# Two-layer conditioned transformer with four-branch gated mixing and feed-forward blocks

A Trainium2 kernel in Tile, and a series of changes to it. Each change is traced through the code, then its result is given.

The kernel keeps the hidden state `h` in SBUF as eight 128-row blocks over 512 columns, 256 latent and 256 context, and runs a feed-forward block, a mixing block and a second feed-forward block in each of two layers. Weights arrive by DMA from `wst` into `raw` tiles, are cut into `hi` and `lo` float32r parts, and `mm3` accumulates three products per block in PSUM. `mixing` runs two attentions, a gated convolution and a Fourier branch, then merges them through gates and projects; `S` is 2 in layer 0 and 1 in layer 1. `spread` interleaves a costed main list with side lists while the code is traced, and so fixes the order in which tiles of one tag are first written. Data dependencies on the tiles, and the limited slots of each tag, order the engines.

## The inputs

The reference program's inputs, by name, type and shape:

~~~text
x: float32 [1, 256, 1024]
c: float32 [1, 1024]
ctx: float32 [1, 256, 1024]
c_ctx: float32 [1024]
ada_w: float32 [2, 1024, 9216]
ada_b: float32 [2, 9216]
norm_g: float32 [2, 3, 1024]
ffn_w1: float32 [2, 2, 1024, 2816]
ffn_w3: float32 [2, 2, 1024, 2816]
ffn_w2: float32 [2, 2, 2816, 1024]
w_in: float32 [2, 1024, 7936]
qk_norm_a: float32 [2, 2, 64]
conv_w: float32 [2, 31, 512]
conv_b: float32 [2, 512]
conv_ln_g: float32 [2, 512]
conv_ln_b: float32 [2, 512]
diff_lam: float32 [2, 4, 64]
diff_subln_g: float32 [2, 128]
w_branch: float32 [2, 4, 512, 1024]
w_out: float32 [2, 1024, 1024]
final_g: float32 [1024]
~~~

## The kernel

This version passes the check below. Parts that the changes do not touch are left out, as marked.

~~~python
import math
from contextlib import ExitStack, nullcontext
import numpy as np
import concourse.bacc as bacc
import concourse.bass as bass
import concourse.tile as tile
from concourse import mybir
from concourse.bass_utils import run_bass_kernel_spmd
F32 = mybir.dt.float32
F32R = mybir.dt.float32r
AF = mybir.ActivationFunctionType
ALU = mybir.AluOpType
AX = mybir.AxisListType
E = mybir.EngineType
PSUM = bass.MemoryType.PSUM
L, D, FF = 2, 1024, 2816
DB, FB = D // 128, FF // 128
T = 256
EPS = 1e-6
A_Q, A_K, A_V, B_A, B_G, C_Q, C_K, C_V, D_U, GATE = (
    0, 512, 640, 768, 1280, 1792, 2304, 2816, 3328, 3840)
TAPS = 31
PAD = 15
LAT, CTX, ALL = slice(0, T), slice(T, 2 * T), slice(0, 2 * T)
N_CHUNKS = L * ((2 * 3 * DB * FB + DB * 62 + 16 * DB + 64) // 8 + 72)
def a_cols(j):
    return np.concatenate([np.arange(64 * j, 64 * j + 64), np.arange(256 + 64 * j, 256 + 64 * j + 64)])
SMALL = {}
# ... lines 29 to 36 left out
N_SMALL = _at + 24
CONSTS = {}
# ... lines 39 to 43 left out
N_CONST = _at
EARLY = CONSTS["cos"][0]
def constants():
    out = np.zeros((128, N_CONST), np.float32)
    def put(name, a):
        o, w = CONSTS[name]
        out[:, o:o + w] = a
# ... lines 51 to 55 left out
    ang = np.tile(np.concatenate([row, row, col, col], axis=1).T, (2, 1))
# ... lines 57 to 70 left out
def lambda_init(l):
    return 0.8 - 0.6 * math.exp(-0.3 * l)
def spread(main, *sides):
    total, at = sum(c for c, _ in main), 0.0
    done = [0] * len(sides)
    for c, step in main:
        step()
        at += c
        for i, side in enumerate(sides):
            upto = min(len(side), int(len(side) * at / total + 1e-6))
            for f in side[done[i]:upto]:
                f()
            done[i] = upto
def stepped(steps, costs):
    return [(c, lambda: next(steps)) for c in costs]
class Chunk:
    def __init__(self, hi, lo):
        self.hi, self.lo = hi, lo
    def __getitem__(self, k):
        return self.hi[:, k], self.lo[:, k]
    def wide(self, k):
        return tuple(t[:, k:k + 4].rearrange("p a b -> p (a b)") for t in (self.hi, self.lo))
class Build:
    def __init__(self, nc, tc, es, d):
        self.nc, self.tc, self.d = nc, tc, d
        self.order = []
        self.after = self.region = None
        pool = lambda name, **kw: es.enter_context(tc.tile_pool(name=name, **kw))
        self.fix = pool("fix", bufs=1)
        self.wp = pool("wp", bufs=3)
        self.tmp = pool("tmp", bufs=2)
        self.ps = pool("ps", bufs=1, space=PSUM)
        self.dram = pool("dram", bufs=1, space=bass.MemoryType.DRAM)
        f = self.fix
        self.small = f.tile([128, N_SMALL], F32, name="small")
        self.const = f.tile([128, EARLY], F32, name="const")
        self.h = f.tile([128, DB, 2 * T], F32, name="h")
        self.nh = f.tile([128, DB, 2 * T], F32R, name="nh")
        self.nl = f.tile([128, DB, 2 * T], F32R, name="nl")
        self.st = f.tile([128, DB, 32], F32, name="st")
        self.mod = [f.tile([128, 72, 2], F32, name=f"mod{l}") for l in range(L)]
        self.lam = [f.tile([128, 4], F32, name=f"lam{l}") for l in range(L)]
        self.eps = f.tile([128, 1], F32, name="eps")
        self.zero = f.tile([128, 1], F32, name="zero")
    def sm(self, *key):
        o, w = SMALL[key if len(key) > 1 else key[0]]
        return self.small[:, o:o + w]
    def cst(self, name):
        o, w = CONSTS[name]
        return self.const[:, o:o + w] if o < EARLY else self.late[:, o - EARLY:o - EARLY + w]
    def temp(self, name, n=512):
        return self.tmp.tile([128, n], F32, tag="t", name=name, bufs=4)
    def held(self, name, n=512):
        return self.tmp.tile([128, n], F32, tag="held", name=name, bufs=2)
    def acc(self, name):
        return self.ps.tile([128, 512], F32, tag="acc", name=name, bufs=2)
    def pair(self, name):
        return self.ps.tile([128, 512], F32, tag="pair", name=name, bufs=2)
    def aux(self, name):
        return self.ps.tile([128, 512], F32, tag="aux", name=name, bufs=4)
    def raw(self, desc, pool=None, tag="raw", bufs=3, soon=True):
        i = len(self.order)
        self.order.append(desc)
        r = (pool or self.wp).tile([128, 1024], F32, tag=tag, name=f"{tag}{i}", bufs=bufs)
        with self.tc.high_priority() if soon else nullcontext():
            self.nc.sync.dma_start(out=r, in_=self.d["wst"][i])
        return r
    def cut(self, r, low="vector", pool=None, bufs=3, into=None):
        i = len(self.order)
        with self.tc.high_priority():
            if into is None:
                hi, lo = ((pool or self.wp).tile([128, 8, 128], F32R, tag=n, name=f"{n}{i}", bufs=bufs) for n in ("hi", "lo"))
# ... lines 143 to 148 left out
    def chunk(self, desc):
        return self.cut(self.raw(desc))
    def columns(self, name, idx, cols):
        return [(name, idx, np.arange(128 * k, 128 * k + 128), cols) for k in range(8)]
    def column(self, name, idx, cols):
        return self.chunk(self.columns(name, idx, cols))
    def mm3(self, out, w, x, start, stop):
        mm = self.nc.tensor.matmul
        mm(out, w[0], x[0], start=start, stop=False)
        mm(out, w[0], x[1], start=False, stop=False)
        mm(out, w[1], x[0], start=False, stop=stop)
    def split(self, hi, lo, src, scale=1.0):
        nc = self.nc
        nc.scalar.activation(out=hi, in_=src, func=AF.Copy, scale=scale)
        if scale == 1.0:
            nc.vector.tensor_tensor(out=lo, in0=src, in1=hi.bitcast(F32), op=ALU.subtract)
        else:
            nc.vector.scalar_tensor_tensor(out=lo, in0=src, scalar=scale, in1=hi.bitcast(F32), op0=ALU.mult,
                                           op1=ALU.subtract)
    def n(self, k, cols):
        return self.nh[:, k, cols], self.nl[:, k, cols]
    def start(self, pool):
# ... lines 171 to 179 left out
        for gi, group in enumerate(groups):
# ... lines 181 to 186 left out
            raw.append(pool.tile([128, DB, 256 * n], F32, name=f"adaraw{gi}"))
# ... lines 188 to 198 left out
        for cols in (LAT, CTX):
            q = pool.tile([128, DB, T], F32, tag="q", name=f"q{cols.start}", bufs=1)
# ... lines 201 to 235 left out
        c = pool.tile([128, 2, D], F32, tag="q", name="condrow", bufs=1)
        nc.sync.dma_start(out=c, in_=d["cond"])
        nc.scalar.activation(out=c, in_=c, func=AF.Silu)
        self.cond = self.dram.tile([128, 2, D], F32, name="cond", tag="cond", bufs=1)
        nc.sync.dma_start(out=self.cond, in_=c)
    def ada(self, l, m, pool):
        nc = self.nc
        raw, st = [], {}
        def load(k):
            raw.append(self.raw([("ada_w", (l,), np.arange(128 * k, 128 * k + 128),
                                  (m * D + 32 * g + (np.arange(DB) * 128)[:, None] + np.arange(32)[None, :]).ravel())
                                 for g in range(4)], pool, "adaraw", DB - 1, False))
        def step(k):
            if k == 0:
                st["ps"] = self.aux(f"ada{l}{m}")
            for g in range(4):
                nc.tensor.matmul(st["ps"][32 * g:32 * g + 32, 0:256], self.st[:, k, :], raw[k][:, 256 * g:256 * g + 256],
                                 start=k == 0, stop=k == DB - 1)
            if k == 0:
                load(DB - 1)
        def end():
            t = self.temp(f"adat{l}{m}", 256)
            nc.vector.transpose(out=t, in_=st["ps"][:, 0:256])
            self.modulated(l, m, t.rearrange("p (b r) -> p b r", r=32)[:, :, 0:2])
        for k in range(DB - 1):
            load(k)
        return [lambda k=k: step(k) for k in range(DB)], end
    def ada_rows(self, l, ms, cond, products):
        nc = self.nc
        nc.sync.dma_start(out=cond, in_=self.cond)
        def step(m, b):
            r = self.raw([("ada_w.T", (l,), m * D + 128 * b + np.arange(128), np.arange(D))])
            for s in range(2):
                nc.vector.scalar_tensor_tensor(out=products[:, s], in0=r, scalar=1.0, in1=cond[:, s], op0=ALU.mult,
                                               op1=ALU.mult, accum_out=self.mod[l][:, m * DB + b, s:s + 1])
            if b == DB - 1:
                self.modulated(l, m, self.mod[l][:, m * DB:(m + 1) * DB, :])
        return [lambda m=m, b=b: step(m, b) for m in ms for b in range(DB)]
# ... lines 274 to 296 left out
    def rstd(self, x, n, count, name, heads=1):
# ... lines 298 to 303 left out
        r = self.tmp.tile([128, 8], F32, tag="rs", name=f"{name}_s", bufs=2)
# ... lines 305 to 307 left out
        w = self.tmp.tile([128, 512], F32, tag="rstd", name=f"{name}_w", bufs=1)
        nc.vector.tensor_copy(out=w[:, 0:n].rearrange("p (m f) -> p m f", m=m),
                              in_=r[:, 0:m].unsqueeze(2).broadcast_to([128, m, n // m]))
        def turn(ps=ps):
            for i in range(nt):
                nc.tensor.transpose(ps[:, 128 * i:128 * i + 128], w[:, 128 * i:128 * i + 128], self.cst("ident"))
            return ps[:, 0:n]
# ... lines 315 to 320 left out
        def mods(b):
            i = 3 * which * DB + b
            return md[:, i + DB, s:s + 1], md[:, i, s:s + 1]
        def start(b):
            t[b] = self.temp(f"nt{b}", T)
            scale, shift = mods(b)
            if b in pooled:
                nc.vector.tensor_tensor(out=t[b], in0=self.h[:, b, cols], in1=r, op=ALU.mult)
                nc.gpsimd.tensor_scalar(out=t[b], in0=t[b], scalar1=scale, scalar2=shift, op0=ALU.mult, op1=ALU.add)
            else:
                nc.vector.scalar_tensor_tensor(out=t[b], in0=self.h[:, b, cols], scalar=scale, in1=r, op0=ALU.mult,
                                               op1=ALU.mult)
        def high(b):
            if b in pooled:
                nc.scalar.activation(out=self.nh[:, b, cols], in_=t[b], func=AF.Copy)
            else:
                nc.scalar.activation(out=self.nh[:, b, cols], in_=t[b], func=AF.Identity, bias=mods(b)[1])
        def low(b):
            hi, lo = self.nh[:, b, cols], self.nl[:, b, cols]
            if b in pooled:
                nc.gpsimd.tensor_tensor(out=lo, in0=t[b], in1=hi.bitcast(F32), op=ALU.subtract)
            else:
                nc.vector.scalar_tensor_tensor(out=lo, in0=t[b], scalar=mods(b)[1], in1=hi.bitcast(F32), op0=ALU.add,
                                               op1=ALU.subtract)
        return start, high, low
    def norm(self, l, which, s, r):
        pooled = (3, 6)
        start, high, low = self.norm_parts(l, which, s, r, pooled)
        def step(i):
            if i - 2 in pooled:
                low(i - 2)
            if i < DB:
                start(i)
            if 0 <= i - 1 < DB:
                high(i - 1)
            if i >= 2 and i - 2 not in pooled:
                low(i - 2)
        return [lambda i=i: step(i) for i in range(DB + 2)]
    def norm_rstd(self, l, which, s):
        return self.rstd(self.ssum[:, (LAT, CTX)[s]], T, D, f"n{l}{which}{s}")
    def park(self, cols):
        self.parked = self.dram.tile([DB, 128, 512], F32, name="parked", tag="parked", bufs=1)
        for b in range(DB):
            self.nc.sync.dma_start(out=self.parked[b, :, cols], in_=self.h[:, b, cols])
    def project(self, l, m, b, block, n, x, w, h0=None, warm=False):
        p = self.acc(f"pr{l}{m}{b}")
        for k in range(n):
            self.mm3(p[:, 0:w], block(b, k), [t[:, 0:w] for t in x(k)], k == 0, k == n - 1)
            if k == n - 1:
                self.epilogue(l, m, b, p, slice(0, w), h0)()
                if warm:
                    t = self.tmp.tile([128, 1], F32, tag="warm", name="warm", bufs=1)
                    self.nc.scalar.activation(out=t, in_=self.ssum[:, 0:1], func=AF.Sqrt)
            if k % 8 == 7 or k == n - 1:
                yield
    def epilogue(self, l, m, b, p, cols, h0=None):
        h = self.h[:, b]
        for s, c in enumerate((LAT, CTX)):
            if cols.start <= c.start < cols.stop:
                self.nc.vector.scalar_tensor_tensor(out=h[:, c], in0=p[:, c], scalar=self.mod[l][:, m * DB + b, s:s + 1],
                                                    in1=(h if h0 is None else h0)[:, c], op0=ALU.mult, op1=ALU.add)
        return self.square(b, cols)
    def close(self, l, m, last, block, n, x, w, h0s, closing, fill=(), fill_end=None, early=0):
        l2, which, first = closing
        two = lambda i: (self.acc, self.pair) if i < 2 else (self.aux, self.aux)
        banks = {b: [p(f"{n}{l}{m}{b}") for p, n in zip(two(i), ("pr", "prc"))] for i, b in enumerate(reversed(last))}
        def product(s, b, k):
            c = (LAT, CTX)[s]
            self.mm3(banks[b][s][:, c], block(b, k), [t[:, c] for t in x(k)], k == 0, k == n - 1)
# ... lines 390 to 413 left out
        if w == T:
            split(2, "gpsimd")
        elif not early:
            split(0, "gpsimd")
        r = turn()
        for f in beside[8:]:
            f()
        steps = self.norm(l2, which, 0, r)
        if w > T:
            adds = {}
            def end(b):
                adds[b] = self.epilogue(l, m, b, banks[b][1], CTX, h0s.get(b))
            if early:
                steps += [lambda i=i: split(i) for i in (0, 1)]
            for i, b in enumerate(last):
                at = max(5 * ((i + 1) * n - early) - 24, 0) // 8
                steps[at:at] = [lambda b=b: end(b)]
# ... lines 431 to 434 left out
            fill_end()
            return
        if not early:
            split(1)
        split(2, "gpsimd")
        self.after = self.context(l2, which)
    def context(self, l, which):
        turn = []
        def norm():
            for f in self.norm(l, which, 1, turn[0]()):
                f()
        return [lambda: turn.append(self.norm_rstd(l, which, 1)), norm]
    def halves(self, banks, widths):
        alone = not self.after
        for part in (LAT, CTX):
            todo = [(i, k) for i, n in enumerate(widths) if n >= part.stop for k in range(DB)]
            for i, k in sorted(todo, key=lambda x: x[1]) if alone else todo:
                self.mm3(banks[i][:, part], self.first[i][k], self.n(k, part), k == 0, k == DB - 1)
                if part is LAT and (i, k) in ((0, 7), (1, 2)) and self.after:
                    self.after.pop(0)()
        self.region.__exit__(None, None, None)
    def ffn_first(self, l, j):
        return [self.columns(n, (l, j), np.arange(128 * i, 128 * i + 128))
                for n, i in (("ffn_w1", 0), ("ffn_w3", 0), ("ffn_w1", 1))]
    def ffn(self, l, j, streams, rounds, closing):
        nc = self.nc
        w = T * len(streams)
        cols = slice(0, w)
        with self.tc.tile_pool(name=f"ffn{l}{j}", bufs=1) as pool:
            gh = pool.tile([128, FB, w], F32R, name="gh")
            gl = pool.tile([128, FB, w], F32R, name="gl")
            spare = lambda i, name, dt: pool.tile([128, 2, D], dt, tag=f"spare{i}", name=name, bufs=1)
            early = self.early
            if not early:
                early = {n: p(n) for n, p in (("p1_0", self.acc), ("p3_0", self.pair), ("p1_1", self.acc))}
                self.halves(list(early.values()), (w, w, w))
            self.early = None
            todo = [(m, k) for m in range(DB) for k in range(FB)]
            chunks = {}
            def column(name, i, key, bank):
                if key in early:
                    return early[key]
                wk = self.column(name, (l, j), np.arange(128 * i, 128 * i + 128))
                p = bank(key)
                for k in range(DB):
                    self.mm3(p[:, cols], wk[k], self.n(k, cols), k == 0, k == DB - 1)
                return p
            def up(i):
                p1 = column("ffn_w1", i, f"p1_{i}", self.acc)
                yield
                p3 = column("ffn_w3", i, f"p3_{i}", self.pair)
                s = self.temp(f"s{i}")
                nc.scalar.activation(out=s[:, cols], in_=p1[:, cols], func=AF.Silu)
                nc.vector.tensor_tensor(out=s[:, cols], in0=s[:, cols], in1=p3[:, cols], op=ALU.mult)
                self.split(gh[:, i, cols], gl[:, i, cols], s[:, cols])
                yield
            def block(m, k):
                c, r = divmod(m * FB + k, 8)
                if c not in chunks:
                    raw = self.raw([("ffn_w2", (l, j), np.arange(128 * k, 128 * k + 128),
                                     np.arange(128 * b, 128 * b + 128)) for b, k in todo[8 * c:8 * c + 8]])
                    at = c - (DB * FB // 8 - 5) if closing else -1
                    chunks[c] = self.cut(raw, into=spare(at, f"w2_{c}", F32R) if at in (0, 1) else None)
                return chunks[c][r]
# ... lines 499 to 525 left out
    def mixing_first(self, l):
        return [self.columns("w_in", (l,), np.arange(c, c + 128)) for c in (A_K, A_V, B_G)]
    def mixing(self, l, closing):
        nc = self.nc
        S = 2 if l == 0 else 1
# ... lines 531 to 533 left out
        with self.tc.tile_pool(name=f"mix{l}", bufs=2) as mp:
            tl = lambda tag, name, bufs, shape=(128, 512), dt=F32: mp.tile(list(shape), dt, tag=tag, name=name,
                                                                            bufs=bufs)
            early = {"ak": self.pair("ak"), "av": self.pair("av"), "bg0": self.acc("bg0")}
            self.late = mp.tile([128, N_CONST - EARLY], F32, name="late", bufs=1)
# ... lines 539 to 543 left out
            def y_tiles(br, i):
                if (br, i) not in y:
                    y[br, i] = (tl("yh", f"yh{br}{i}", 8, (128, w), F32R), tl("yl", f"yl{br}{i}", 8, (128, w), F32R))
                return y[br, i]
            def win(base, n, name, columns=None):
                if name in early:
                    return early[name]
                wk = self.column("w_in", (l,), np.arange(base, base + 128) if columns is None else columns)
                p = self.acc(name)
                for k in range(DB):
                    self.mm3(p[:, 0:n], wk[k], self.n(k, slice(0, n)), k == 0, k == DB - 1)
                return p
            cw = tl("cw", "cw", 1, (128, 4, TAPS))
            nc.vector.tensor_scalar(out=cw, in0=self.sm("conv_w", l).rearrange("p (i k) -> p i k", k=TAPS),
                                    scalar1=0.5, scalar2=None, op0=ALU.mult)
            conv_out = [tl(f"cv{i}", f"cv{i}", 1, (128, S, T)) for i in range(4)]
            pads, half = {}, {}
            def b_gate(i):
                p = win(B_G + 128 * i, w, f"bg{i}")
                half[i] = self.temp(f"bth{i}")
                nc.scalar.activation(out=half[i][:, 0:w], in_=p[:, 0:w], func=AF.Tanh, scale=0.5)
            def b_value(i):
                p = win(B_A + 128 * i, w, f"ba{i}")
                yp = tl("yp", f"yp{i}", 2, (128, S, T + 2 * PAD))
                nc.gpsimd.memset(yp[:, :, 0:PAD], 0.0)
                nc.gpsimd.memset(yp[:, :, PAD + T:], 0.0)
                nc.vector.scalar_tensor_tensor(out=yp[:, :, PAD:PAD + T],
                                               in0=half[i][:, 0:w].rearrange("p (s t) -> p s t", t=T), scalar=1.0,
                                               in1=p[:, 0:w].rearrange("p (s t) -> p s t", t=T),
                                               op0=ALU.add, op1=ALU.mult)
                pads[i] = yp
            def taps(i, k0, k1):
                o, yp = conv_out[i], pads[i]
                for k in range(k0, k1):
                    x, wk = yp[:, :, k:k + T], cw[:, i, k:k + 1]
                    if k == 0:
                        nc.vector.tensor_scalar(out=o, in0=x, scalar1=wk, scalar2=self.sm("conv_b", l)[:, i:i + 1],
                                                op0=ALU.mult, op1=ALU.add)
                    else:
                        nc.vector.scalar_tensor_tensor(out=o, in0=x, scalar=wk, in1=o, op0=ALU.mult, op1=ALU.add)
            cn = {}
            def conv_mean():
                o = [t.rearrange("p s t -> p (s t)") for t in conv_out]
                s = self.temp("cs")
                nc.vector.tensor_tensor(out=s[:, 0:w], in0=o[0], in1=o[1], op=ALU.add)
                for i in (2, 3):
                    nc.vector.tensor_tensor(out=s[:, 0:w], in0=s[:, 0:w], in1=o[i], op=ALU.add)
                ps = self.aux("cmean")
                nc.tensor.matmul(ps[:, 0:w], self.cst("ones"), s[:, 0:w], start=True, stop=True)
                s2 = self.held("cs2")
                for i in range(4):
                    nc.vector.scalar_tensor_tensor(out=o[i], in0=ps[:, 0:w], scalar=-1.0 / 512, in1=o[i],
                                                   op0=ALU.mult, op1=ALU.add)
                    if i == 0:
                        nc.scalar.activation(out=s2[:, 0:w], in_=o[i], func=AF.Square)
                    else:
                        q = self.temp(f"csq{i}")
                        nc.scalar.activation(out=q[:, 0:w], in_=o[i], func=AF.Square)
                        nc.vector.tensor_tensor(out=s2[:, 0:w], in0=s2[:, 0:w], in1=q[:, 0:w], op=ALU.add)
                cn["s2"] = s2
            def conv_rstd():
                cn["r"] = self.rstd(cn["s2"][:, 0:w], w, 512, f"cln{l}")
            def conv_turn():
                cn["r"] = cn["r"]()
            def conv_norm(i):
                o = conv_out[i].rearrange("p s t -> p (s t)")
                nc.vector.tensor_tensor(out=o, in0=o, in1=cn["r"], op=ALU.mult)
                nc.gpsimd.tensor_scalar(out=o, in0=o, scalar1=self.sm("ln_g", l)[:, i:i + 1],
                                        scalar2=self.sm("ln_b", l)[:, i:i + 1], op0=ALU.mult, op1=ALU.add)
                t = self.temp(f"cth{i}")
                nc.scalar.activation(out=t[:, 0:w], in_=o, func=AF.Tanh, scale=0.5)
                nc.vector.scalar_tensor_tensor(out=o, in0=t[:, 0:w], scalar=1.0, in1=o, op0=ALU.add, op1=ALU.mult)
                yh, yl = y_tiles(1, i)
                self.split(yh, yl, o, 0.5)
            fsd, fab = {}, {}
            def f_columns(g):
                p = win(D_U + 128 * g, w, f"du{g}")
                u = self.temp(f"u{g}")
                nc.scalar.activation(out=u[:, 0:w], in_=p[:, 0:w], func=AF.Copy)
                uv = u[:, 0:w].rearrange("p (s e t) -> p s e t", e=2, t=128)
                sd = tl("e", f"sd{g}", 4, (128, S, 2, 128))
                nc.vector.tensor_tensor(out=sd[:, :, 0], in0=uv[:, :, 0], in1=uv[:, :, 1], op=ALU.add)
                nc.vector.tensor_tensor(out=sd[:, :, 1], in0=uv[:, :, 0], in1=uv[:, :, 1], op=ALU.subtract)
                fsd[g] = sd
            def f_channels(g):
                for s in range(S):
                    q = self.aux(f"fa{g}{s}")
                    for e in range(2):
                        nc.tensor.matmul(q[:, 256 * e:256 * e + 256], fsd[g][:, s, e], self.cst("chan"), start=True,
                                         stop=True)
                    a = tl("pt", f"ab{g}{s}", 4, (128, 2, 2, 128))
                    nc.scalar.activation(out=a.rearrange("p e c f -> p (e c f)"), in_=q, func=AF.Copy)
                    fab[g, s] = a
            def f_tokens(g):
                o = self.aux(f"fo{g}")
                for s in range(S):
                    for e, (cn_, sn_) in enumerate((("ce", "se"), ("co", "so"))):
                        v = o[:, 256 * s + 128 * e:256 * s + 128 * e + 128]
                        nc.tensor.matmul(v, fab[g, s][:, e, 0], self.cst(cn_), start=True, stop=False)
                        nc.tensor.matmul(v, fab[g, s][:, e, 1], self.cst(sn_), start=False, stop=True)
                yh, yl = y_tiles(3, g)
                src = o[:, 0:w].rearrange("p (s e r) -> p s r e", s=S, e=2)
                form = lambda a: a.rearrange("p (s r e) -> p s r e", s=S, e=2)
                self.split(form(yh), form(yl), src)
            def rope(t):
                rot = self.temp("rot", T)
                nc.vector.stream_shuffle(out=rot, in_=t[:, LAT], mask=[(i + 16) % 32 for i in range(32)])
                nc.vector.tensor_tensor(out=t[:, LAT], in0=t[:, LAT], in1=self.cst("cos"), op=ALU.mult)
                nc.vector.tensor_tensor(out=rot, in0=rot, in1=self.cst("sin"), op=ALU.mult)
                nc.vector.tensor_tensor(out=t[:, LAT], in0=t[:, LAT], in1=rot, op=ALU.add)
            HALF = ((slice(0, 64), slice(64, 128)), (slice(64, 128), slice(0, 64)))
            def stack_q(t, n, name):
                out = []
                for a, (own, other) in enumerate(HALF):
                    sq = tl("sq", f"{name}{a}", 4, (128, w), F32R)
                    nc.scalar.activation(out=sq[own, 0:n], in_=t[own, 0:n], func=AF.Copy)
                    nc.vector.tensor_tensor(out=sq[other, 0:n], in0=t[own, 0:n], in1=sq[own, 0:n].bitcast(F32),
                                            op=ALU.subtract)
                    out.append(sq)
                return out
            def stack_k(t, name):
                out = []
                for a, (own, other) in enumerate(HALF):
                    kh = tl("kk", f"{name}h{a}", 6, (128, 512), F32R)
                    kl = tl("kk", f"{name}l{a}", 6, (128, 512), F32R)
                    for dst in (own, other):
                        nc.scalar.activation(out=kh[dst], in_=t[own], func=AF.Copy)
                    nc.vector.tensor_tensor(out=kl[own], in0=t[own], in1=kh[own].bitcast(F32), op=ALU.subtract)
                    nc.vector.tensor_copy(out=kl[other], in_=kl[own].bitcast(F32))
                    out.append((kh, kl))
                return out
            def qk_normed(p, n, g, name):
                t, s = self.held(f"{name}t"), self.temp(f"{name}s")
                nc.scalar.activation(out=t[:, 0:n], in_=p[:, 0:n], func=AF.Copy)
                nc.scalar.activation(out=s[:, 0:n], in_=p[:, 0:n], func=AF.Square)
                turn = self.rstd(s[:, 0:n], n, 64, name, 2)
                def finish():
                    nc.vector.scalar_tensor_tensor(out=t[:, 0:n], in0=t[:, 0:n], scalar=g, in1=turn(), op0=ALU.mult,
                                                   op1=ALU.mult)
                    rope(t)
                    return t
                return finish
            def scores(sq, kt, qt, name):
                keys = ALL if qt < 2 else CTX
                nk = keys.stop - keys.start
                qs = slice(128 * qt, 128 * qt + 128)
                p = self.aux(f"s{name}")
                nc.tensor.matmul(p[:, 0:nk], sq[:, qs], kt[0][:, keys], start=True, stop=False)
                nc.tensor.matmul(p[:, 0:nk], sq[:, qs], kt[1][:, keys], start=False, stop=True)
                st = tl("stat", f"st{name}", 4, (128, 2))
                nc.vector.tensor_reduce(out=st[:, 0:1], in_=p[:, 0:nk], axis=AX.X, op=ALU.max, negate=True)
                e = tl("e", f"e{name}", 4)
                nc.scalar.activation(out=e[:, 0:nk], in_=p[:, 0:nk], func=AF.Exp, bias=st[:, 0:1],
                                     accum_out=st[:, 1:2])
                nc.vector.reciprocal(out=st[:, 1:2], in_=st[:, 1:2])
                return e, st, nk
            def scaled(e, nk, by):
                nc.scalar.activation(out=e[:, 0:nk], in_=e[:, 0:nk], func=AF.Copy, scale=by)
            def turned(e, nk, name):
                p = self.aux(f"tp{name}")
                for k in range(nk // 128):
                    nc.tensor.transpose(p[:, 128 * k:128 * k + 128], e[:, 128 * k:128 * k + 128], self.cst("ident"))
                t = tl("pt", f"pt{name}", 4)
                nc.scalar.activation(out=t[:, 0:nk], in_=p[:, 0:nk], func=AF.Copy)
                return t
            va = tl("va", "va", 1, (128, 4, 128))
            qg = tl("qg", "qg", 1, (128, 1))
            nc.vector.tensor_scalar(out=qg, in0=self.sm("qk_g", l)[:, 0:1], scalar1=0.125, scalar2=None, op0=ALU.mult)
            ak, aq, ae, at = [], {}, {}, {}
            def a_k():
                turn = qk_normed(win(A_K, 512, "ak"), 512, self.sm("qk_g", l)[:, 1:2], f"ak{l}")
                return lambda: ak.extend(stack_k(turn(), "ak"))
            def a_v():
                p = win(A_V, 512, "av")
                t = self.temp("avt")
                nc.scalar.activation(out=t, in_=p, func=AF.Copy)
                tp = self.aux("avp")
                for k in range(4):
                    nc.tensor.transpose(tp[:, 128 * k:128 * k + 128], t[:, 128 * k:128 * k + 128], self.cst("ident"))
                nc.scalar.activation(out=va.rearrange("p a b -> p (a b)"), in_=tp, func=AF.Copy)
            def a_q(j):
                aq[j] = qk_normed(win(None, w, f"aq{j}", a_cols(j)), w, qg, f"aq{l}{j}")
            def a_q_turn(j):
                aq[j] = stack_q(aq[j](), w, f"aq{j}")
            def a_scores(j, qt):
                for a in range(2):
                    e, st, nk = scores(aq[j][a], ak[a], qt, f"a{j}{qt}{a}")
                    scaled(e, nk, st[:, 1:2])
                    ae[j, qt, a] = e, nk
            def a_turn(j, qt):
                at[j, qt] = [turned(*ae[j, qt, a], f"a{j}{qt}{a}") for a in range(2)]
            def a_values(j, qt):
                yh, yl = y_tiles(0, j)
                o = self.aux(f"ao{j}{qt}")
                n, k0 = (4, 0) if qt < 2 else (2, 2)
                for k in range(n):
                    for a in range(2):
                        nc.tensor.matmul(o[64 * a:64 * a + 64, 0:128], va[:, k0 + k, 64 * a:64 * a + 64],
                                         at[j, qt][a][:, 128 * k:128 * k + 128], start=k == 0, stop=k == n - 1)
                qs = slice(128 * qt, 128 * qt + 128)
                self.split(yh[:, qs], yl[:, qs], o[:, 0:128])
# ... lines 745 to 747 left out
            def c_v(k2):
# ... lines 749 to 759 left out
                if k2 == DB - 2:
                    for t in range(4):
                        nc.scalar.activation(out=vc[:, t], in_=cvp[t], func=AF.Copy)
            def c_q(h):
                p = win(C_Q + 128 * h, w, f"cq{h}")
                t = self.held(f"cqt{h}")
                nc.scalar.activation(out=t[:, 0:w], in_=p[:, 0:w], func=AF.Copy, scale=0.125)
                rope(t)
                cq[h] = stack_q(t, w, f"cq{h}")
            def c_k(h):
                p = win(C_K + 128 * h, 512, f"ck{h}")
                t = self.held(f"ckt{h}")
                nc.scalar.activation(out=t, in_=p, func=AF.Copy)
                rope(t)
                ck[h] = stack_k(t, f"ck{h}")
            def c_scores(h, qt):
                e0, s0, nk = scores(cq[h][0], ck[h][0], qt, f"c{h}{qt}0")
                e1, s1, nk = scores(cq[h][1], ck[h][1], qt, f"c{h}{qt}1")
                nc.vector.tensor_tensor(out=s1[:, 1:2], in0=s1[:, 1:2], in1=lam[:, 2:3], op=ALU.mult)
                scaled(e1, nk, s1[:, 1:2])
                nc.vector.scalar_tensor_tensor(out=e0[:, 0:nk], in0=e0[:, 0:nk], scalar=s0[:, 1:2], in1=e1[:, 0:nk],
                                               op0=ALU.mult, op1=ALU.add)
                ce[h, qt] = e0, nk
            def c_turn(h, qt):
                ct[h, qt] = turned(*ce[h, qt], f"c{h}{qt}")
            def c_values(h, qt):
                s = qt // 2
                if qt == 0:
# ... lines 788 to 794 left out
                nc.scalar.activation(out=oc[:, 128 * qt:128 * qt + 128], in_=o[:, 0:128], func=AF.Copy)
            def c_norm(h, qt):
                if qt == 2 * S - 1:
                    oc, q = co[h], self.temp(f"oq{h}")
                    nc.scalar.activation(out=q[:, 0:w], in_=oc[:, 0:w], func=AF.Square)
                    cr[h] = self.rstd(q[:, 0:w], w, 128, f"cs{l}{h}")
            def c_out(h, qt):
                if qt == 2 * S - 1:
                    oc = co[h][:, 0:w]
                    nc.vector.scalar_tensor_tensor(out=oc, in0=oc, scalar=lam[:, 3:4], in1=cr[h](), op0=ALU.mult,
                                                   op1=ALU.mult)
                    self.split(*y_tiles(2, h), oc)
            gates = {}
            def gate(br, m):
                p = win(GATE + br * D + 128 * m, w, f"g{br}{m}")
                gates[br, m] = tl("gate", f"gt{br}{m}", 3, (128, w))
                nc.scalar.activation(out=gates[br, m], in_=p[:, 0:w], func=AF.Tanh, scale=0.5)
            def branch(br, m2, first):
                rows = (lambda k: a_cols(k)) if br == 0 else (lambda k: np.arange(128 * k, 128 * k + 128))
                ch = self.chunk([("w_branch", (l, br), rows(k), np.arange(128 * m, 128 * m + 128))
# ... lines 815 to 824 left out
            def finish(ms):
                for m in ms:
                    self.split(self.nh[:, m, cols], self.nl[:, m, cols], z[m], 0.5)
            def merge(br, first=False, last=False):
                out = [(8, lambda m=m: gate(br, m)) for m in range(3)]
                for m2 in range(0, DB, 2):
                    out.append((8, lambda m2=m2: branch(br, m2, first)))
                    out += [(8, lambda m=m: gate(br, m)) for m in (m2 + 3, m2 + 4) if m < DB]
                    if last and m2 >= 4:
                        out.append((0, lambda m2=m2: finish(range(6) if m2 == 4 else (m2, m2 + 1))))
                return out
            h0, columns = {}, {}
            last = tuple(range(DB - 1 - S, DB))
            def block(b, k):
                if b not in columns:
                    columns[b] = self.column("w_out", (l,), np.arange(128 * b, 128 * b + 128))
                return columns[b][k]
            def fetch(b):
                h0[b] = tl("pt", f"h0{b}", 4)
                nc.sync.dma_start(out=h0[b][:, cols], in_=self.parked[b, :, cols])
            mixed = lambda k: (self.nh[:, k], self.nl[:, k])
            def out_proj(b):
                fetch(b)
                next(self.project(l, 5, b, block, DB, mixed, w, h0[b], b == DB - len(last) - 1))
            pairs = [(j, qt) for j in range(4) for qt in range(2 * S)]
            n = len(pairs)
            def lagged(stages, extra):
                side = []
                lag = max(d for d, _ in stages)
                for i in range(n + lag):
                    side += extra.get(i, [])
                    for d, f in stages:
                        if 0 <= i - d < n:
                            side.append(lambda f=f, a=pairs[i - d]: f(*a))
                return side
            per = 2 * S
            side_a = lagged([(2, a_values), (1, a_turn), (0, a_scores)],
                            {per * j - d: [lambda f=f, j=j: f(j)] for j in range(1, 4) for d, f in ((2, a_q), (1, a_q_turn))})
            side_c = lagged([(3, c_out), (2, c_values), (2, c_norm), (1, c_turn), (0, c_scores)],
                            {per * h - 1: [lambda h=h: c_q(h), lambda h=h: c_k(h)] for h in range(1, 4)})
            conv = [lambda i=i, k=k: taps(i, k, min(k + 3, TAPS)) for i in range(4) for k in range(0, TAPS, 3)]
            nconv = len(conv) // 4
            conv_tail = [conv_mean, conv_rstd, conv_turn] + [lambda i=i: conv_norm(i) for i in range(4)]
            turn = a_k()
            a_v()
            b_gate(0)
            b_value(0)
            turn()
            for k in range(0, DB, 2):
                c_v(k)
            a_q(0)
            b_gate(1)
            a_q_turn(0)
            b_value(1)
            def four(g, between):
                def step():
                    f_channels(g)
                    between()
                    f_tokens(g)
                return (8 + 4 * S, step)
            def b_block(i):
                return [(8, lambda: b_gate(i)), (8, lambda: b_value(i))]
            gates_first = merge(3, first=True)
            fourier = [(8, lambda: f_columns(0))] + [four(g, lambda g=g: f_columns(g + 1)) for g in range(3)]
            fourier.append(four(3, gates_first.pop(0)[1]))
            at1, at2 = 2 * nconv + 2, 3 * nconv
            spread(fourier + gates_first[:6] + b_block(2) + gates_first[6:] + [(8, lambda: c_q(0)), (8, lambda: c_k(0))],
                   side_a, conv[:at1])
            spread(b_block(3) + merge(0), side_c, conv[at1:at2])
            spread(merge(2), conv[at2:] + conv_tail)
            spread(merge(1, last=True) + [(8, lambda b=b: out_proj(b)) for b in range(last[0])])
            fill, fill_end = self.ada(1, 8, mp) if l == 1 else ((), None)
            for f in fill[:1]:
                f()
            for b in last:
                fetch(b)
            self.close(l, 5, last, block, DB, mixed, w, h0, closing, fill[1:], fill_end)
    def run(self):
        nc = self.nc
        self.region = self.tc.manual_schedule(engines={E.PE, E.DVE, E.Activation, E.Pool, E.SP})
        self.region.__enter__()
        with self.tc.tile_pool(name="first", bufs=1) as pool:
            self.start(pool)
        self.region.__exit__(None, None, None)
        self.ffn(0, 0, (0, 1), (0, range(2, 9)), (0, 1, self.mixing_first(0)))
        self.mixing(0, (0, 2, self.ffn_first(0, 1)))
        self.ffn(0, 1, (0, 1), (1, range(4)), (1, 0, self.ffn_first(1, 0)))
        self.ffn(1, 0, (0, 1), (1, range(4, 8)), (1, 1, self.mixing_first(1)))
        self.mixing(1, (1, 2, self.ffn_first(1, 1)))
        self.ffn(1, 1, (0,), (), None)
        gain = self.sm("final_g")
        pooled = (0, 1)
        for b in pooled:
            h = self.h[:, b, LAT]
            nc.gpsimd.tensor_scalar(out=h, in0=h, scalar1=gain[:, b:b + 1], scalar2=self.zero, op0=ALU.mult, op1=ALU.add)
        turn = self.rstd(self.ssum[:, LAT], T, D, "final")
        r = turn()
        copy = self.temp("final_r", T)
        nc.scalar.activation(out=copy, in_=turn(self.aux("final2")), func=AF.Copy)
        for b in range(DB):
            h = self.h[:, b, LAT]
# ... lines 926 to 934 left out
    def put(key, v):
        o, w = SMALL[key]
        out[:, o:o + w] = v
# ... lines 938 to 950 left out
def kernel(**inputs):
# ... lines 952 to 961 left out
    d = {n: nc.dram_tensor(n, v.shape, F32, kind="ExternalInput").ap() for n, v in arrays.items()}
    d["wst"] = nc.dram_tensor("wst", (N_CHUNKS, 128, 1024), F32, kind="ExternalInput").ap()
    d["out"] = nc.dram_tensor("out", (128, 8, T), F32, kind="ExternalOutput").ap()
# ... lines 965 to 984 left out
~~~

## The check

Each version is built for the chip and then run in the instruction-level simulator with its race detector on. The run must end, and the outputs must be finite and agree with the reference within bounds. A version can fail by a data race (a PSUM bank conflict among them), a semaphore race, a deadlock, NaN or inf, wrong values, a read of memory that it has not written, or a refusal by the build. The simulator fills memory that was never written with NaN and refuses most reads of bytes that still belong to an earlier tile. Tile gives a tile its slot at its first write; tiles of one tag take their slots in the order in which the code first writes them, while other ready work may be reordered; a deadlock over slots is found when the kernel is built.

## Change 1, to the kernel above

~~~diff
--- before.py
+++ after.py
@@ -96,14 +96,23 @@
         self.order = []
         self.after = self.region = None
         pool = lambda name, **kw: es.enter_context(tc.tile_pool(name=name, **kw))
+        self.tiny = pool("tiny", bufs=1)
         self.fix = pool("fix", bufs=1)
         self.wp = pool("wp", bufs=3)
         self.tmp = pool("tmp", bufs=2)
         self.ps = pool("ps", bufs=1, space=PSUM)
         self.dram = pool("dram", bufs=1, space=bass.MemoryType.DRAM)
         f = self.fix
+        for i in range(2):
+            self.tiny.tile([128, 8], F32, tag="rs", name=f"rs{i}", bufs=2)
+        self.tiny.tile([128, 1], F32, tag="warm", name="warm", bufs=1)
+        self.lam = [f.tile([128, 4], F32, name=f"lam{l}") for l in range(L)]
+        self.eps = f.tile([128, 1], F32, name="eps")
         self.small = f.tile([128, N_SMALL], F32, name="small")
+        self.mod = [f.tile([128, 72, 2], F32, name=f"mod{l}") for l in range(L)]
+        self.zero = f.tile([128, 32], F32, name="zero")[:, 0:1]
         self.const = f.tile([128, EARLY], F32, name="const")
+        self.st = f.tile([128, DB, 32], F32, name="st")
         self.h = f.tile([128, DB, 2 * T], F32, name="h")
         self.nh = f.tile([128, DB, 2 * T], F32R, name="nh")
         self.nl = f.tile([128, DB, 2 * T], F32R, name="nl")
@@ -577,8 +586,13 @@
                 for k in range(k0, k1):
                     x, wk = yp[:, :, k:k + T], cw[:, i, k:k + 1]
                     if k == 0:
-                        nc.vector.tensor_scalar(out=o, in0=x, scalar1=wk, scalar2=self.sm("conv_b", l)[:, i:i + 1],
+                        (nc.gpsimd if i == 1 else nc.vector).tensor_scalar(out=o, in0=x, scalar1=wk, scalar2=self.sm("conv_b", l)[:, i:i + 1],
                                                 op0=ALU.mult, op1=ALU.add)
+                    elif i == 1:
+                        q = tl("tap", f"tap{k}", 1, (128, S, T))
+                        nc.gpsimd.tensor_scalar(out=q, in0=x, scalar1=wk, scalar2=self.zero, op0=ALU.mult,
+                                                op1=ALU.add)
+                        nc.gpsimd.tensor_tensor(out=o, in0=o, in1=q, op=ALU.add)
                     else:
                         nc.vector.scalar_tensor_tensor(out=o, in0=x, scalar=wk, in1=o, op0=ALU.mult, op1=ALU.add)
             cn = {}
@@ -698,7 +712,7 @@
                 nc.vector.reciprocal(out=st[:, 1:2], in_=st[:, 1:2])
                 return e, st, nk
             def scaled(e, nk, by):
-                nc.scalar.activation(out=e[:, 0:nk], in_=e[:, 0:nk], func=AF.Copy, scale=by)
+                nc.vector.tensor_scalar(out=e[:, 0:nk], in0=e[:, 0:nk], scalar1=by, scalar2=None, op0=ALU.mult)
             def turned(e, nk, name):
                 p = self.aux(f"tp{name}")
                 for k in range(nk // 128):
@@ -858,9 +872,9 @@
                             side.append(lambda f=f, a=pairs[i - d]: f(*a))
                 return side
             per = 2 * S
-            side_a = lagged([(2, a_values), (1, a_turn), (0, a_scores)],
+            side_a = lagged([(0, a_scores), (1, a_turn), (2, a_values)],
                             {per * j - d: [lambda f=f, j=j: f(j)] for j in range(1, 4) for d, f in ((2, a_q), (1, a_q_turn))})
-            side_c = lagged([(3, c_out), (2, c_values), (2, c_norm), (1, c_turn), (0, c_scores)],
+            side_c = lagged([(0, c_scores), (1, c_turn), (3, c_out), (2, c_values), (2, c_norm)],
                             {per * h - 1: [lambda h=h: c_q(h), lambda h=h: c_k(h)] for h in range(1, 4)})
             conv = [lambda i=i, k=k: taps(i, k, min(k + 3, TAPS)) for i in range(4) for k in range(0, TAPS, 3)]
             nconv = len(conv) // 4
@@ -876,22 +890,15 @@
             b_gate(1)
             a_q_turn(0)
             b_value(1)
-            def four(g, between):
-                def step():
-                    f_channels(g)
-                    between()
-                    f_tokens(g)
-                return (8 + 4 * S, step)
-            def b_block(i):
-                return [(8, lambda: b_gate(i)), (8, lambda: b_value(i))]
-            gates_first = merge(3, first=True)
-            fourier = [(8, lambda: f_columns(0))] + [four(g, lambda g=g: f_columns(g + 1)) for g in range(3)]
-            fourier.append(four(3, gates_first.pop(0)[1]))
-            at1, at2 = 2 * nconv + 2, 3 * nconv
-            spread(fourier + gates_first[:6] + b_block(2) + gates_first[6:] + [(8, lambda: c_q(0)), (8, lambda: c_k(0))],
-                   side_a, conv[:at1])
-            spread(b_block(3) + merge(0), side_c, conv[at1:at2])
-            spread(merge(2), conv[at2:] + conv_tail)
+            def four(g):
+                return [(8, lambda: f_columns(g)), (8, lambda: f_columns(g + 1)), (8 * S, lambda: f_channels(g)),
+                        (4 * S, lambda: f_tokens(g)), (8 * S, lambda: f_channels(g + 1)),
+                        (4 * S, lambda: f_tokens(g + 1))]
+            spread([(8, lambda: c_q(0)), (8, lambda: c_k(0)), (8, lambda: b_gate(2)), (8, lambda: b_value(2))]
+                   + four(0), side_a, conv[:2 * nconv])
+            spread(merge(0, first=True) + [(8, lambda: b_gate(3)), (8, lambda: b_value(3))] + four(2) + merge(3),
+                   side_c, conv[2 * nconv:3 * nconv], [lambda: None] * (3 * nconv) + conv[3 * nconv:])
+            spread(merge(2), conv_tail)
             spread(merge(1, last=True) + [(8, lambda b=b: out_proj(b)) for b in range(last[0])])
             fill, fill_end = self.ada(1, 8, mp) if l == 1 else ((), None)
             for f in fill[:1]:
~~~

The change rewrites the order of the mixing steps, moves the taps of `conv_out[1]` to GpSimd through a `tap` tile, puts `scaled` on VectorE, and declares extra tiles in `tiny` and `fix`. Two things are to be checked: whether the `kk` and `held` slots that the early `c_k(0)` needs come free without a cyclic wait, and whether the `e` and `pt` slots do so under the new order.

`c_k(0)` is the second step of the first `spread`, so `stack_k` writes four `kk` tiles while the four of `ak` live. Six slots take two; the others wait for the last `a_scores(3, qt)`, which reads `aq[3]` and `ak`, never `ck[0]`. Meanwhile `ckt0` keeps one `held` slot, and the `a_q(j)` tiles share the other in turn, each freed by `stack_q`. As `cq[0]` keeps two of four `sq` slots, that waits for the last `a_scores` of `j - 1`. No link leads back to `ck[0]`.

Two `sd` tiles and two score pairs want six of four `e` slots; the turn just behind frees them, its transposes needing only `aux`. For `pt` with `S = 2`, 27 of 54 side entries precede `f_channels(0)`, and four turned tiles are live. That step costs 16 of 96, so entry 28, an `a_values`, stands before `f_tokens(0)`. Its `aux` write follows `fa00` and `fa01` but precedes `fo0`, so it frees slots for `ab00` and `ab01`. With `S = 1`, entry 21 falls there. Later `ct` and `ab` need at most two each.

Verdict: it passes the check.

Result: the version passed the check.

## Change 2, on top of change 1

This one passes the check and is taken as given; a later change starts from it.

~~~diff
--- before.py
+++ after.py
@@ -96,23 +96,14 @@
         self.order = []
         self.after = self.region = None
         pool = lambda name, **kw: es.enter_context(tc.tile_pool(name=name, **kw))
-        self.tiny = pool("tiny", bufs=1)
         self.fix = pool("fix", bufs=1)
         self.wp = pool("wp", bufs=3)
         self.tmp = pool("tmp", bufs=2)
         self.ps = pool("ps", bufs=1, space=PSUM)
         self.dram = pool("dram", bufs=1, space=bass.MemoryType.DRAM)
         f = self.fix
-        for i in range(2):
-            self.tiny.tile([128, 8], F32, tag="rs", name=f"rs{i}", bufs=2)
-        self.tiny.tile([128, 1], F32, tag="warm", name="warm", bufs=1)
-        self.lam = [f.tile([128, 4], F32, name=f"lam{l}") for l in range(L)]
-        self.eps = f.tile([128, 1], F32, name="eps")
         self.small = f.tile([128, N_SMALL], F32, name="small")
-        self.mod = [f.tile([128, 72, 2], F32, name=f"mod{l}") for l in range(L)]
-        self.zero = f.tile([128, 32], F32, name="zero")[:, 0:1]
         self.const = f.tile([128, EARLY], F32, name="const")
-        self.st = f.tile([128, DB, 32], F32, name="st")
         self.h = f.tile([128, DB, 2 * T], F32, name="h")
         self.nh = f.tile([128, DB, 2 * T], F32R, name="nh")
         self.nl = f.tile([128, DB, 2 * T], F32R, name="nl")
@@ -704,7 +695,7 @@
                 p = self.aux(f"s{name}")
                 nc.tensor.matmul(p[:, 0:nk], sq[:, qs], kt[0][:, keys], start=True, stop=False)
                 nc.tensor.matmul(p[:, 0:nk], sq[:, qs], kt[1][:, keys], start=False, stop=True)
-                st = tl("stat", f"st{name}", 4, (128, 2))
+                st = tl("stat", f"st{name}", 4, (128, 16))[:, 0:2]
                 nc.vector.tensor_reduce(out=st[:, 0:1], in_=p[:, 0:nk], axis=AX.X, op=ALU.max, negate=True)
                 e = tl("e", f"e{name}", 4)
                 nc.scalar.activation(out=e[:, 0:nk], in_=p[:, 0:nk], func=AF.Exp, bias=st[:, 0:1],
@@ -712,7 +703,7 @@
                 nc.vector.reciprocal(out=st[:, 1:2], in_=st[:, 1:2])
                 return e, st, nk
             def scaled(e, nk, by):
-                nc.vector.tensor_scalar(out=e[:, 0:nk], in0=e[:, 0:nk], scalar1=by, scalar2=None, op0=ALU.mult)
+                nc.scalar.activation(out=e[:, 0:nk], in_=e[:, 0:nk], func=AF.Copy, scale=by)
             def turned(e, nk, name):
                 p = self.aux(f"tp{name}")
                 for k in range(nk // 128):
~~~

## Change 3, to the kernel above

~~~diff
--- before.py
+++ after.py
@@ -621,7 +621,7 @@
                 u = self.temp(f"u{g}")
                 nc.scalar.activation(out=u[:, 0:w], in_=p[:, 0:w], func=AF.Copy)
                 uv = u[:, 0:w].rearrange("p (s e t) -> p s e t", e=2, t=128)
-                sd = tl("e", f"sd{g}", 4, (128, S, 2, 128))
+                sd = tl("e", f"sd{g}", 5, (128, S, 2, 128))
                 nc.vector.tensor_tensor(out=sd[:, :, 0], in0=uv[:, :, 0], in1=uv[:, :, 1], op=ALU.add)
                 nc.vector.tensor_tensor(out=sd[:, :, 1], in0=uv[:, :, 0], in1=uv[:, :, 1], op=ALU.subtract)
                 fsd[g] = sd
@@ -692,7 +692,7 @@
                 nc.tensor.matmul(p[:, 0:nk], sq[:, qs], kt[1][:, keys], start=False, stop=True)
                 st = tl("stat", f"st{name}", 4, (128, 2))
                 nc.vector.tensor_reduce(out=st[:, 0:1], in_=p[:, 0:nk], axis=AX.X, op=ALU.max, negate=True)
-                e = tl("e", f"e{name}", 4)
+                e = tl("e", f"e{name}", 5)
                 nc.scalar.activation(out=e[:, 0:nk], in_=p[:, 0:nk], func=AF.Exp, bias=st[:, 0:1],
                                      accum_out=st[:, 1:2])
                 nc.vector.reciprocal(out=st[:, 1:2], in_=st[:, 1:2])
@@ -858,9 +858,9 @@
                             side.append(lambda f=f, a=pairs[i - d]: f(*a))
                 return side
             per = 2 * S
-            side_a = lagged([(2, a_values), (1, a_turn), (0, a_scores)],
+            side_a = lagged([(0, a_scores), (1, a_turn), (2, a_values)],
                             {per * j - d: [lambda f=f, j=j: f(j)] for j in range(1, 4) for d, f in ((2, a_q), (1, a_q_turn))})
-            side_c = lagged([(3, c_out), (2, c_values), (2, c_norm), (1, c_turn), (0, c_scores)],
+            side_c = lagged([(0, c_scores), (1, c_turn), (3, c_out), (2, c_values), (2, c_norm)],
                             {per * h - 1: [lambda h=h: c_q(h), lambda h=h: c_k(h)] for h in range(1, 4)})
             conv = [lambda i=i, k=k: taps(i, k, min(k + 3, TAPS)) for i in range(4) for k in range(0, TAPS, 3)]
             nconv = len(conv) // 4
@@ -876,19 +876,14 @@
             b_gate(1)
             a_q_turn(0)
             b_value(1)
-            def four(g, between):
-                def step():
-                    f_channels(g)
-                    between()
-                    f_tokens(g)
-                return (8 + 4 * S, step)
+            def four(g):
+                return [(8, lambda: f_columns(g)), (8, lambda: f_columns(g + 1)), (3, lambda: f_channels(g)),
+                        (3, lambda: f_tokens(g)), (3, lambda: f_channels(g + 1)), (3, lambda: f_tokens(g + 1))]
             def b_block(i):
                 return [(8, lambda: b_gate(i)), (8, lambda: b_value(i))]
-            gates_first = merge(3, first=True)
-            fourier = [(8, lambda: f_columns(0))] + [four(g, lambda g=g: f_columns(g + 1)) for g in range(3)]
-            fourier.append(four(3, gates_first.pop(0)[1]))
+            first = merge(3, first=True)
             at1, at2 = 2 * nconv + 2, 3 * nconv
-            spread(fourier + gates_first[:6] + b_block(2) + gates_first[6:] + [(8, lambda: c_q(0)), (8, lambda: c_k(0))],
+            spread(four(0) + four(2) + first[:6] + b_block(2) + first[6:] + [(8, lambda: c_q(0)), (8, lambda: c_k(0))],
                    side_a, conv[:at1])
             spread(b_block(3) + merge(0), side_c, conv[at1:at2])
             spread(merge(2), conv[at2:] + conv_tail)
~~~

The change gives tag `e` five slots, emits scores before turns and values in `side_a` and `side_c`, and issues the Fourier steps in groups of two columns. Two things are to be checked: whether the five `e` slots, shared by `sd` and the score tiles, come free without a cyclic wait, and whether the four `pt` slots, shared by `ab` and the turned tiles, do so as well.

With `S = 1` the peak on `e` comes after `f_columns(3)`: `sd2`, `sd3`, `ea010`, `ea011`, `ea100` and `ea101` want five slots. `ea101` waits for `sd2`, whose reader `f_channels(2)` needs only an `aux` bank for `fa20`. This place does not close a circle.

On `pt` the main list costs 28 + 28 + 96 + 16 + 16 = 184, and `side_a` has 30 entries when `S = 1`. After `f_tokens(2)` `at` is 50, and int(8.15) = 8 entries are out. The fifth is `a_turn(0, 0)` and the eighth `a_turn(0, 1)`, so `pta000`, `pta001`, `pta010` and `pta011` fill all four slots; `f_tokens(2)` has read `ab20`. Entry 9, `a_values(0, 0)`, needs `at` = 56, which is after `f_tokens(3)`.

`f_channels(3)` comes first, and `ab30` needs a slot. Only `a_values` steps free one, and the first of them, `a_values(0, 0)`, must first write `ao00` in `aux`. `fo3` precedes `ao00` in that tag, and its first matmul reads `fab[3, 0]`, which is `ab30`. In layer 1 each waits for the next: `ab30`, `a_values(0, 0)`, `fo3`, `ab30`.

Verdict: it deadlocks.

Result: the version deadlocked.

~~~text
DeadlockException: Deadlock detected!
Tile adaraw511_17496 (needed by I-17497, InstDMACopy from kernel.py::136) is waiting for a slot of tag 'adaraw' of pool 'mix1' (bufs=7); all of that tag's slots are held by adaraw504_17477, adaraw505_17479, adaraw506_17481, adaraw507_17483, adaraw508_17485, adaraw509_17487, adaraw510_17489.
Tile ab30_14219 (needed by I-14220, InstActivation from kernel.py::635) is waiting for a slot of tag 'pt' of pool 'mix1' (bufs=4); all of that tag's slots are held by pta000_14072, pta001_14079, pta010_14207, pta011_14214.
Tile gt33_14521 (needed by I-14522, InstActivation from kernel.py::811) is waiting for a slot of tag 'gate' of pool 'mix1' (bufs=3); all of that tag's slots are held by gt30_14277, gt31_14327, gt32_14381.
[cut]
~~~

## Change 4, on top of change 2

~~~diff
--- before.py
+++ after.py
@@ -695,7 +695,7 @@
                 p = self.aux(f"s{name}")
                 nc.tensor.matmul(p[:, 0:nk], sq[:, qs], kt[0][:, keys], start=True, stop=False)
                 nc.tensor.matmul(p[:, 0:nk], sq[:, qs], kt[1][:, keys], start=False, stop=True)
-                st = tl("stat", f"st{name}", 4, (128, 16))[:, 0:2]
+                st = tl("stat", f"st{name}", 4, (128, 2))
                 nc.vector.tensor_reduce(out=st[:, 0:1], in_=p[:, 0:nk], axis=AX.X, op=ALU.max, negate=True)
                 e = tl("e", f"e{name}", 4)
                 nc.scalar.activation(out=e[:, 0:nk], in_=p[:, 0:nk], func=AF.Exp, bias=st[:, 0:1],
@@ -703,7 +703,7 @@
                 nc.vector.reciprocal(out=st[:, 1:2], in_=st[:, 1:2])
                 return e, st, nk
             def scaled(e, nk, by):
-                nc.scalar.activation(out=e[:, 0:nk], in_=e[:, 0:nk], func=AF.Copy, scale=by)
+                nc.vector.tensor_scalar(out=e[:, 0:nk], in0=e[:, 0:nk], scalar1=by, scalar2=None, op0=ALU.mult)
             def turned(e, nk, name):
                 p = self.aux(f"tp{name}")
                 for k in range(nk // 128):
~~~

The change narrows the `stat` tile from 16 columns to two and moves the multiply in `scaled` from ScalarE to VectorE. Two things are to be checked: whether `tensor_scalar` reads `st[:, 1:2]` only after `reciprocal` and, in `c_scores`, the multiply by `lam` have written it, and whether the `e`, `pt` and `aux` slots come free without a cyclic wait with `scaled` on VectorE.

In `scores`, Exp writes `st[:, 1:2]` through `accum_out` and `reciprocal` rewrites it; only then does `a_scores` call `scaled(e, nk, st[:, 1:2])`. In `c_scores` the multiply by `lam[:, 2:3]` stands before `scaled(e1, nk, s1[:, 1:2])`. Writer and reader now share VectorE, and the Trainium skill (VectorE: DVE Perf Modes) says that program order alone can leave such a `[P,1]` scalar stale. Both accesses name the same two-column tile, so the framework places the wait between them.

`scaled` works in place and takes no slot. Exp still finishes the `aux` score tile, and transposes still finish the `e` tile that is turned; `e1` ends at the combine in `c_scores`. A full `e` tag thus waits for a turn, whose inputs are already scored.

At the tight point in `pt` with `S = 2`, 27 of 54 side entries precede `f_channels(0)`, with four turned tiles live. Entry 28, an `a_values`, stands before `f_tokens(0)`; its `aux` tile follows `fa00` and `fa01` and precedes `fo0`. It takes a third `aux` bank and frees two `pt` slots for `ab00` and `ab01`. With `S = 1`, 20 of 30 entries precede `f_channels(0)`, and entry 21, also an `a_values`, does the same for `ab00`.

Verdict: it passes the check.

Result: the version passed the check.
